# A change to a kernel

A Trainium2 kernel in Tile. Each change is traced through the code before it is run; then its result is given, and at the end why.

## The inputs

From the reference program:

~~~python
D_MODEL = 1024
BATCH = 1
SEQ = 1024
DEPTH = 2
F32 = jnp.float32
N_MIXERS = 4
GRID_W = 64
MEM_LEN = 256
NORM_EPS = 1e-6
ATT_HEADS = 16
ATT_KV_HEADS = 4
ATT_HEAD_DIM = D_MODEL // ATT_HEADS
ATT_Q_W = ATT_HEADS * ATT_HEAD_DIM
ATT_KV_W = ATT_KV_HEADS * ATT_HEAD_DIM
ROPE_THETA = 10000.0
WINDOW = 128
ATT_BLOCK = 128
NA_ROWS_MAX = 8
NA_COLS = 16
NA_QCOLS = 16
NA_KCOLS = NA_QCOLS + NA_COLS
X_HEADS = 4
X_HEAD_DIM = 128
X_W = X_HEADS * X_HEAD_DIM
HG_KEY_DIM = 128
HG_HEADS = D_MODEL // HG_KEY_DIM
HG_VAL_DIM = D_MODEL // HG_HEADS
HG_W = HG_HEADS * HG_KEY_DIM
HG_CHUNK = 16
SSM_INNER = 2 * D_MODEL
SSM_HEAD_DIM = 64
SSM_HEADS = SSM_INNER // SSM_HEAD_DIM
SSM_GROUPS = 8
SSM_HEADS_PER_GROUP = SSM_HEADS // SSM_GROUPS
SSM_STATE = 128
SSM_CONV = 5
SSM_CHUNK = 64
SSM_CONV_DIM = SSM_INNER + 2 * SSM_GROUPS * SSM_STATE
D_FF = 2816
FFN_CONV = 3
A_IN_W = ATT_Q_W + 2 * ATT_KV_W + X_W
B_IN_W = 5 * HG_W + X_W
D_IN_W = ATT_Q_W + 2 * ATT_KV_W + X_W
~~~

The reference program's inputs, by name, type and shape:

~~~text
x: float32 [1, 1024, 1024]
mem: float32 [1, 256, 1024]
norm_g: float32 [2, 4, 1024]
mem_norm_g: float32 [1024]
w_mem_kv: float32 [2, 1024, 1024]
a_w_in: float32 [1, 1024, 2048]
a_sink: float32 [1, 16]
a_w_out: float32 [1, 1536, 1024]
b_w_in: float32 [1, 1024, 5632]
b_lb_logits: float32 [2, 2, 1024]
b_norm_g: float32 [1, 1024]
b_w_out: float32 [1, 1536, 1024]
c_w_in: float32 [0, 1024, 6720]
c_conv_w: float32 [0, 5, 4096]
c_conv_b: float32 [0, 4096]
c_dt_bias: float32 [0, 2, 32]
c_a_log: float32 [0, 2, 32]
c_d: float32 [0, 32]
c_norm_g: float32 [0, 2048]
c_w_out: float32 [0, 2560, 1024]
d_w_in: float32 [0, 1024, 2048]
d_rpb: float32 [0, 16, 15, 31]
d_w_out: float32 [0, 1536, 1024]
ffn_w_in: float32 [2, 1024, 5632]
ffn_conv_w: float32 [2, 3, 2816]
ffn_conv_b: float32 [2, 2816]
ffn_w_out: float32 [2, 2816, 1024]
~~~

## The kernel

This version passes the check below. Parts that the changes do not touch are left out, as marked.

~~~python
import numpy as np
import concourse.bass as bass
import concourse.tile as tile
from concourse import mybir
F32 = mybir.dt.float32
F32R = mybir.dt.float32r
BF16 = mybir.dt.bfloat16
U8 = mybir.dt.uint8
AF = mybir.ActivationFunctionType
ALU = mybir.AluOpType
AX = mybir.AxisListType
PSUM = bass.MemoryType.PSUM
DRAM = bass.MemoryType.DRAM
P = 128
T = 1024
D = 1024
NT = T // P
KT = D // P
NF = 22
EPS = 1e-6
XSCALE = float(np.float32(128.0 ** -0.5))
NEG = -1e30
RING = 5
STAGE = 2
def build(tc, A, out, stop_after=None, dbg=None):
    nc = tc.nc
    act, dve, pool, pe = nc.scalar, nc.vector, nc.gpsimd, nc.tensor
    bc = lambda ap, shape: ap.to_broadcast(shape)
    dram = tc.alloc_tile_pool(name="dram", bufs=1, space=DRAM)
    oT = [dram.tile([12, P, T], F32, name=f"oT{l}") for l in range(2)]
    h1d = [dram.tile([T, D], F32, name=f"h1d{l}") for l in range(2)]
    h2d = dram.tile([T, D], F32, name="h2d")
    cp = tc.alloc_tile_pool(name="const", bufs=1)
    stg = tc.alloc_tile_pool(name="stage", bufs=STAGE)
    ring = tc.alloc_tile_pool(name="ring", bufs=RING)
    up = tc.alloc_tile_pool(name="uT", bufs=1)
    ident = cp.tile([P, P], F32, name="ident")
    nc.sync.dma_start(ident, A["ident"])
    nhalf = cp.tile([P, 8], F32, name="nhalf")
    pool.memset(nhalf, -0.5)
    uh = up.tile([P, KT, T], F32R, name="uh")
    ul = up.tile([P, KT, T], F32R, name="ul")
    def wunit(src, n=1024):
        st = stg.tile([P, 1024], F32, tag="st", name="st")
        h = ring.tile([P, 1024], F32R, tag="wh", name="wh")
        l = ring.tile([P, 1024], F32R, tag="wl", name="wl")
        nc.sync.dma_start(st[:, :n], src)
        act.copy(h[:, :n], st[:, :n])
        dve.tensor_tensor(l[:, :n], st[:, :n], h[:, :n].bitcast(F32), op=ALU.subtract)
        return h, l
    def mm3(o, ah, al, bh, bl, first, last):
        pe.matmul(o, ah, bh, start=first, stop=False)
        pe.matmul(o, ah, bl, start=False, stop=False)
        pe.matmul(o, al, bh, start=False, stop=last)
    def split(h, l, src):
        act.copy(h, src)
        dve.tensor_tensor(l, src, h.bitcast(F32), op=ALU.subtract)
    def rstd_of(pl, ss, n, count, tag):
        ms = pl.tile([P, n], F32, tag=tag + "ms", name=tag + "ms")
        dve.tensor_scalar(ms, ss, 1.0 / count, EPS, op0=ALU.mult, op1=ALU.add)
        rs = pl.tile([P, n], F32, tag=tag + "rs", name=tag + "rs")
        pool.tensor_tensor(rs, ms, nhalf[:, :n], op=ALU.pow)
        return rs
    def sumsq(pl, src, ss, tag="junk"):
        j = pl.tile([P, 1024], BF16, tag=tag, bufs=1, name=tag)
        n = src.shape[-1]
        act.activation(j[:, :n], src, AF.Square, accum_out=ss)
    def grow(pl, src_row, name):
        g = pl.tile([P, D], F32, tag=name, bufs=1, name=name)
        nc.sync.dma_start(g, src_row.to_broadcast([P, D]))
        return g
    def norm_T(pl, pst, src, g, dh, dl, t, tag="n"):
        ss = pl.tile([P, 1], F32, tag=tag + "ss", name=tag + "ss")
        sumsq(pl, src, ss)
        rs = rstd_of(pl, ss, 1, D, tag)
        u = pl.tile([P, D], F32, tag=tag + "u", name=tag + "u")
        dve.scalar_tensor_tensor(u, src, rs[:, 0:1], g, op0=ALU.mult, op1=ALU.mult)
        for b in range(2):
            ps = pst.tile([P, 4, P], F32, tag="pt", name="pt")
            for k in range(4):
                pe.transpose(ps[:, k, :], u[:, (4 * b + k) * P:(4 * b + k + 1) * P], ident)
            split(dh[:, 4 * b:4 * b + 4, t * P:(t + 1) * P],
                  dl[:, 4 * b:4 * b + 4, t * P:(t + 1) * P], ps)
    def memory_kv(l, kp, tp, pst, psb):
        mh = tp.tile([P, KT, 256], F32R, bufs=1, name="mh")
        ml = tp.tile([P, KT, 256], F32R, bufs=1, name="ml")
        g = grow(tp, A["mem_norm_g"], "gm")
        for t in range(2):
            mt = tp.tile([P, D], F32, tag="x", bufs=3, name="memt")
            nc.sync.dma_start(mt, A["mem"][t * P:(t + 1) * P, :])
            norm_T(tp, pst, mt, g, mh, ml, t)
        kmh = kp.tile([P, 4, 256], F32R, name="kmh")
        kml = kp.tile([P, 4, 256], F32R, name="kml")
        vmh = kp.tile([P, 2, 512], F32R, name="vmh")
        vml = kp.tile([P, 2, 512], F32R, name="vml")
        for h in range(4):
            wh, wl = wunit(A["wmk"][l, h])
            ps = psb.tile([P, 512], F32, tag="pb", name="pb")
            for k in range(KT):
                c = slice(k * P, (k + 1) * P)
                mm3(ps[:, :256], wh[:, c], wl[:, c], mh[:, k, :], ml[:, k, :], k == 0, k == KT - 1)
            split(kmh[:, h, :], kml[:, h, :], ps[:, :256])
        pv = [psb.tile([P, 512], F32, tag="pb", name="pb") for _ in range(2)]
        for u in range(4):
            wh, wl = wunit(A["wmv"][l, u])
            for i in range(2):
                k = 2 * u + i
                c = slice(i * 512, (i + 1) * 512)
                for t in range(2):
                    m = slice(t * P, (t + 1) * P)
                    mm3(pv[t], mh[:, k, m], ml[:, k, m], wh[:, c], wl[:, c], k == 0, k == KT - 1)
        for t in range(2):
            split(vmh[:, t, :], vml[:, t, :], pv[t])
        return kmh, kml, vmh, vml
    def cross(l, kv, wp, pst, psb):
        kmh, kml, vmh, vml = kv
        for h in range(4):
            wh, wl = wunit(A["wxq"][l, h])
            for b in range(2):
                ps = psb.tile([P, 512], F32, tag="pb", name="pb")
                for k in range(KT):
                    c = slice(k * P, (k + 1) * P)
                    m = slice(b * 512, (b + 1) * 512)
                    mm3(ps, wh[:, c], wl[:, c], uh[:, k, m], ul[:, k, m], k == 0, k == KT - 1)
                xh = wp.tile([P, 512], F32R, tag="xh", name="xh")
                xl = wp.tile([P, 512], F32R, tag="xl", name="xl")
                split(xh, xl, ps)
                pt = [wp.tile([P, 4, 256], F32, tag="xp", name="xp")]
                sums = wp.tile([P, 4], F32, tag="xsum", name="xsum")
                nm = wp.tile([P, 4], F32, tag="xnm", name="xnm")
                rd = wp.tile([P, 4], F32, tag="xrd", name="xrd")
                for i in range(2):
                    s = psb.tile([P, 2, 256], F32, tag="pb", name="pb")
                    for j in range(2):
                        m = slice((2 * i + j) * P, (2 * i + j + 1) * P)
                        mm3(s[:, j, :], xh[:, m], xl[:, m], kmh[:, h, :], kml[:, h, :], True, True)
                    e = slice(2 * i, 2 * i + 2)
                    dve.reduce_max(nm[:, e], s, axis=AX.X)
                    dve.tensor_scalar_mul(nm[:, e], nm[:, e], -XSCALE)
                    for j in range(2):
                        q = 2 * i + j
                        act.activation(pt[0][:, q, :], s[:, j, :], AF.Exp, bias=nm[:, q:q + 1],
                                       scale=XSCALE, accum_out=sums[:, q:q + 1])
                dve.reciprocal(rd, sums)
                for q in range(4):
                    pool.tensor_scalar_mul(pt[0][:, q, :], pt[0][:, q, :], rd[:, q:q + 1])
                po = psb.tile([P, 512], F32, tag="pb", name="pb")
                for m in range(2):
                    tp = pst.tile([P, 4, P], F32, tag="pt", name="pt")
                    for q in range(4):
                        pe.transpose(tp[:, q, :], pt[0][:, q, m * P:(m + 1) * P], ident)
                    ph = wp.tile([P, 512], F32R, tag="xph", name="xph")
                    pl = wp.tile([P, 512], F32R, tag="xpl", name="xpl")
                    split(ph, pl, tp.rearrange("p a b -> p (a b)"))
                    hd = slice(h * P, (h + 1) * P)
                    mm3(po, vmh[:, m, hd], vml[:, m, hd], ph, pl, m == 0, m == 1)
                ot = wp.tile([P, 512], F32, tag="xo", name="xo")
                act.copy(ot, po)
                nc.sync.dma_start(oT[l][8 + h, :, b * 512:(b + 1) * 512], ot)
    def window():
        ap_ = tc.alloc_tile_pool(name="attn", bufs=2, reuse_waits="tile")
        psp = tc.alloc_tile_pool(name="aps", bufs=1, space=PSUM, reuse_waits="tile")
        cos = ap_.tile([P, NT, 32], F32, bufs=1, name="cos")
        sin = ap_.tile([P, NT, 2, 32], F32, bufs=1, name="sin")
        wmask = ap_.tile([P, 384], F32, bufs=1, name="wmask")
        sk = ap_.tile([P, 16], F32, bufs=1, name="sk")
        sk8 = ap_.tile([P, 16], F32, bufs=1, name="sk8")
        nc.sync.dma_start(cos, A["cos"])
        nc.sync.dma_start(sin, A["sin"])
        nc.sync.dma_start(wmask, A["wmask"])
        nc.sync.dma_start(sk, A["a_sink"].to_broadcast([P, 16]))
        dve.tensor_scalar_mul(sk8, sk, 8.0)
        c4 = lambda ap: ap.rearrange("p (h a c) -> p h a c", a=2, c=32)
        def proj(g):
            us = [wunit(A["wqkv"][g, u], 768) for u in range(4)]
            qs = [ap_.tile([P, T], F32R, tag="qs", bufs=6, name="qs") for _ in range(4)]
            kh = ap_.tile([P, T], F32R, tag="kh", name="kh")
            kl = ap_.tile([P, T], F32R, tag="kl", name="kl")
            v = ap_.tile([P, NT, P], F32R, tag="v", name="v")
            for b in range(2):
                tps = None
                rqs = []
                for tt in range(4):
                    t = 4 * b + tt
                    ps = psp.tile([P, 384], F32, tag="pj", bufs=2, name="pj")
                    for k in range(KT):
                        wh, wl = us[k // 2]
                        c = slice((k % 2) * 384, (k % 2 + 1) * 384)
                        m = slice(t * P, (t + 1) * P)
                        mm3(ps, uh[:, k, m], ul[:, k, m], wh[:, c], wl[:, c], k == 0, k == KT - 1)
                    t1 = ap_.tile([P, 320], F32, tag="t1", name="t1")
                    t2 = ap_.tile([P, 320], F32, tag="t2", name="t2")
                    rq = ap_.tile([P, 384], F32, tag="rq", bufs=5, name="rq")
                    cb = bc(cos[:, t, :].unsqueeze(1).unsqueeze(1), [P, 5, 2, 32])
                    sb = bc(sin[:, t, :, :].unsqueeze(1), [P, 5, 2, 32])
                    dve.tensor_tensor(c4(t1), c4(ps[:, :320]), cb, op=ALU.mult)
                    dve.tensor_tensor(c4(t2), c4(ps[:, :320])[:, :, ::-1, :], sb, op=ALU.mult)
                    pool.tensor_tensor(rq[:, :320], t1, t2, op=ALU.add)
                    pool.tensor_tensor(rq[:, 320:], t1[:, 256:], t2[:, 256:], op=ALU.add)
                    act.copy(v[:, t, :64], ps[:, 320:])
                    dve.tensor_tensor(v[:, t, 64:], ps[:, 320:], v[:, t, :64].bitcast(F32), op=ALU.subtract)
                    rqs.append(rq)
                hs = slice(b * 512, (b + 1) * 512)
                for w in range(3):
                    tp = psp.tile([P, 4, P], F32, tag="pt", bufs=2, name="pt")
                    for tt in range(4):
                        pe.transpose(tp[:, tt, :], rqs[tt][:, w * P:(w + 1) * P], ident)
                    tp = tp.rearrange("p a b -> p (a b)")
                    if w == 2:
                        split(kh[:, hs], kl[:, hs], tp)
                    else:
                        lo, hi = slice(0, 64), slice(64, 128)
                        q0, q1 = qs[2 * w], qs[2 * w + 1]
                        act.copy(q0[lo, hs], tp[lo])
                        dve.tensor_tensor(q0[hi, hs], tp[lo], q0[lo, hs].bitcast(F32), op=ALU.subtract)
                        act.copy(q1[hi, hs], tp[hi])
                        dve.tensor_tensor(q1[lo, hs], tp[hi], q1[hi, hs].bitcast(F32), op=ALU.subtract)
            return qs, kh, kl, v
        def attend(g, qkv):
            qs, kh, kl, v = qkv
            for b in range(2):
                o = ap_.tile([64, 4, 512], F32, tag="o", bufs=1, name="o")
                for nn in range(4):
                    n = 4 * b + nn
                    lo, hi = max(n - 1, 0), min(n + 2, NT)
                    w = (hi - lo) * P
                    mo = (lo - (n - 1)) * P
                    sm = ap_.tile([P, 4, 384], F32, tag="sm", name="sm")
                    st = {x: ap_.tile([P, 4], F32, tag=x, name=x) for x in ("mx", "nm", "es", "su", "rd")}
                    for j in range(4):
                        s = psp.tile([P, 384], F32, tag="ps", bufs=2, name="ps")
                        m = slice(n * P, (n + 1) * P)
                        pe.matmul(s[:, :w], qs[j][:, m], kh[:, lo * P:hi * P], start=True, stop=False)
                        pe.matmul(s[:, :w], qs[j][:, m], kl[:, lo * P:hi * P], start=False, stop=True)
                        hd = 4 * g + j
                        dve.tensor_tensor_reduce(out=sm[:, j, :w], in0=s[:, :w], in1=wmask[:, mo:mo + w],
                                                 scale=1.0, scalar=sk8[:, hd:hd + 1], op0=ALU.add, op1=ALU.max,
                                                 accum_out=st["mx"][:, j:j + 1])
                    dve.tensor_scalar_mul(st["nm"], st["mx"], -0.125)
                    dve.tensor_tensor(st["es"], sk[:, 4 * g:4 * g + 4], st["nm"], op=ALU.add)
                    act.activation(st["es"], st["es"], AF.Exp)
                    for j in range(4):
                        act.activation(sm[:, j, :w], sm[:, j, :w], AF.Exp, bias=st["nm"][:, j:j + 1], scale=0.125,
                                       accum_out=st["su"][:, j:j + 1])
                    dve.tensor_tensor(st["su"], st["su"], st["es"], op=ALU.add)
                    dve.reciprocal(st["rd"], st["su"])
                    for j in range(4):
                        pool.tensor_scalar_mul(sm[:, j, :w], sm[:, j, :w], st["rd"][:, j:j + 1])
                    po = psp.tile([P, 4, P], F32, tag="po", bufs=2, name="po")
                    for c in range(hi - lo):
                        tp = psp.tile([P, 4, P], F32, tag="pt", bufs=2, name="pt")
                        for j in range(4):
                            pe.transpose(tp[:, j, :], sm[:, j, c * P:(c + 1) * P], ident)
                        ph = ap_.tile([P, 4, P], F32R, tag="ph", bufs=2, name="ph")
                        pl = ap_.tile([P, 4, P], F32R, tag="pl", bufs=2, name="pl")
                        split(ph, pl, tp)
                        pe.matmul(po, v[:, lo + c, :], ph, start=c == 0, stop=False)
                        pe.matmul(po, v[:, lo + c, :], pl, start=False, stop=c == hi - lo - 1)
                    ov = o[:, :, nn * P:(nn + 1) * P]
                    act.copy(ov, po[64:])
                    dve.tensor_tensor(ov, po[:64], ov, op=ALU.add)
                for hp in range(2):
                    nc.sync.dma_start(
                        oT[0][2 * g:2 * g + 2, hp * 64:(hp + 1) * 64, b * 512:(b + 1) * 512].rearrange("a d t -> d a t"),
                        o[:, hp::2, :])
        cur = proj(0)
        for g in range(4):
            attend(g, cur)
            if g < 3:
                cur = proj(g + 1)
        psp.release()
        ap_.release()
    def w_out(l, src, key):
        wp = tc.alloc_tile_pool(name=f"wo{l}", bufs=2, reuse_waits="tile")
        psp = tc.alloc_tile_pool(name=f"wops{l}", bufs=2, space=PSUM, reuse_waits="tile")
        g1 = grow(wp, A["norm_g"][l, 1:2, :], "g1")
        g2 = grow(wp, A["norm_g"][l, 2:3, :], "g2")
        y0 = wp.tile([P, NT, 512], F32, bufs=1, name="y0")
        for b in range(2):
            us = [wunit(A[key][b, u]) for u in range(6)] if RING >= 6 else None
            if us is None:
                us = []
                for u in range(6):
                    if u < RING:
                        us.append(wunit(A[key][b, u]))
                    else:
                        h = wp.tile([P, 1024], F32R, tag="xwh", bufs=1, name="xwh")
                        lo_ = wp.tile([P, 1024], F32R, tag="xwl", bufs=1, name="xwl")
                        st = stg.tile([P, 1024], F32, tag="st", name="st")
                        nc.sync.dma_start(st, A[key][b, u])
                        split(h, lo_, st)
                        us.append((h, lo_))
            for t in range(NT):
                ts_ = slice(t * P, (t + 1) * P)
                o = wp.tile([P, 12, P], F32, tag="o", bufs=1, name="o")
                nc.sync.dma_start(o, oT[l][:, :, ts_].rearrange("k p t -> p k t"))
                oh = wp.tile([P, 12, P], F32R, tag="oh", bufs=2, name="oh")
                ol = wp.tile([P, 12, P], F32R, tag="ol", bufs=2, name="ol")
                split(oh, ol, o)
                ps = psp.tile([P, 512], F32, tag="pb", bufs=4, name="pb")
                for k in range(12):
                    wh, wl = us[k // 2]
                    c = slice((k % 2) * 512, (k % 2 + 1) * 512)
                    mm3(ps, oh[:, k, :], ol[:, k, :], wh[:, c], wl[:, c], k == 0, k == 11)
                if b == 0:
                    act.copy(y0[:, t, :], ps)
                    continue
                x = wp.tile([P, D], F32, tag="x", bufs=1, name="x")
                nc.sync.dma_start(x, src[ts_, :])
                s2 = wp.tile([P, 2], F32, tag="s2", name="s2")
                sumsq(wp, y0[:, t, :], s2[:, 0:1])
                sumsq(wp, ps, s2[:, 1:2])
                ss = wp.tile([P, 1], F32, tag="ss1", name="ss1")
                dve.tensor_tensor(ss, s2[:, 0:1], s2[:, 1:2], op=ALU.add)
                rs = rstd_of(wp, ss, 1, D, "p")
                h1 = wp.tile([P, D], F32, tag="h1", bufs=2, name="h1")
# ... lines 317 to 323 left out
    def ffn(l, dst, gnext):
        fp = tc.alloc_tile_pool(name=f"ff{l}", bufs=2, reuse_waits="tile")
        psp = tc.alloc_tile_pool(name=f"ffps{l}", bufs=2, space=PSUM, reuse_waits="tile")
        cw = fp.tile([P, NF, 3], F32, bufs=1, name="cw")
        cb = fp.tile([P, NF], F32, bufs=1, name="cb")
        nc.sync.dma_start(cw, A["conv_w"][l])
        nc.sync.dma_start(cb, A["conv_b"][l])
        y = fp.tile([P, NT, D], F32, bufs=1, name="y")
        def first(f):
            wg, wu = wunit(A["ffw1"][l, 2 * f]), wunit(A["ffw1"][l, 2 * f + 1])
            pg = psp.tile([P, T], F32, tag="pgu", bufs=2, name="pg")
            pu = psp.tile([P, T], F32, tag="pgu", bufs=2, name="pu")
# ... lines 336 to 342 left out
            c = fp.tile([P, T], F32, tag="c", name="c")
# ... lines 344 to 348 left out
            hh = fp.tile([P, T], F32R, tag="hh", name="hh")
            hl = fp.tile([P, T], F32R, tag="hl", name="hl")
            split(hh, hl, c)
            return hh, hl
        def second(f, hid):
            hh, hl = hid
            wh, wl = wunit(A["ffw2"][l, f])
            for t in range(NT):
                m = slice(t * P, (t + 1) * P)
                for b in range(2):
                    c = slice(b * 512, (b + 1) * 512)
                    ps = psp.tile([P, 512], F32, tag="py", bufs=4, name="py")
# ... lines 361 to 371 left out
        np_ = tc.alloc_tile_pool(name=f"fn{l}", bufs=2, reuse_waits="tile")
        g3 = grow(np_, A["norm_g"][l, 3:4, :], "g3")
        g0 = grow(np_, A["norm_g"][l + 1, 0:1, :], "g0") if gnext else None
        for t in range(NT):
            ts_ = slice(t * P, (t + 1) * P)
            x = np_.tile([P, D], F32, tag="x", bufs=1, name="x")
            nc.sync.dma_start(x, h1d[l][ts_, :])
            ss = np_.tile([P, 1], F32, tag="ss1", name="ss1")
            sumsq(np_, y[:, t, :], ss)
# ... lines 381 to 383 left out
            dve.tensor_tensor(yt, yt, x, op=ALU.add)
            nc.sync.dma_start(dst[ts_, :], yt)
            if gnext:
                pst = PT(psp)
                norm_T(np_, pst, yt, g0, uh, ul, t)
        np_.release()
        psp.release()
        fp.release()
    class PT:
        def __init__(self, pl):
            self.pl = pl
        def tile(self, shape, dt, tag, name):
            return self.pl.tile(shape, dt, tag="py", bufs=4, name=name)
    def hgrn():
        l = 1
        wp = tc.alloc_tile_pool(name="hg", bufs=2, reuse_waits="tile")
        psp = tc.alloc_tile_pool(name="hgps", bufs=1, space=PSUM, reuse_waits="tile")
        one = lambda shape, name, dt=F32: wp.tile(shape, dt, bufs=1, name=name)
        lg = one([P, 2, 2, 8], "lg")
        nc.sync.dma_start(lg, A["lb_logits"])
        bng = one([P, 8], "bng")
        nc.sync.dma_start(bng, A["b_norm_g"])
        gm = [one([P, 512], f"gm{d}", U8) for d in range(2)]
        for d in range(2):
            gf = wp.tile([P, 512], F32, tag="E", bufs=4, name="gf")
            nc.sync.dma_start(gf, A["gmask"][d])
            dve.tensor_copy(gm[d], gf)
        smask = one([P, 512], "smask")
# ... lines 412 to 428 left out
        def proj(h):
            r = {"q": [], "s": [[], []]}
            us = [wunit(A["wvg"][h, u]) for u in range(2)]
            v = wp.tile([P, NT, P], F32, tag="v", name="v")
            gs = wp.tile([P, NT, P], F32, tag="gs", name="gs")
            for t2 in range(4):
                ps = psp.tile([P, 2, 2, P], F32, tag="pj", bufs=3, name="pj")
                for i in range(2):
                    m = slice((2 * t2 + i) * P, (2 * t2 + i + 1) * P)
                    for k in range(KT):
                        wh, wl = us[k // 4]
                        c = slice((k % 4) * 256, (k % 4 + 1) * 256)
                        mm3(ps[:, i, :, :].rearrange("p a b -> p (a b)"), uh[:, k, m], ul[:, k, m],
                            wh[:, c], wl[:, c], k == 0, k == KT - 1)
                e = slice(2 * t2, 2 * t2 + 2)
                act.activation(gs[:, e, :], ps[:, :, 1, :], AF.Sigmoid)
                dve.tensor_tensor(gs[:, e, :], ps[:, :, 1, :], gs[:, e, :], op=ALU.mult)
                dve.tensor_copy(v[:, e, :], ps[:, :, 0, :])
            r["v"], r["gs"] = v, gs
            us = [wunit(A["wqz"][h, u]) for u in range(3)]
            for b in range(2):
                for w in range(3):
                    ps = psp.tile([P, 512], F32, tag="pj", bufs=3, name="pj")
                    wh, wl = us[w]
                    m = slice(b * 512, (b + 1) * 512)
                    for k in range(KT):
                        c = slice(k * P, (k + 1) * P)
                        mm3(ps, wh[:, c], wl[:, c], uh[:, k, m], ul[:, k, m], k == 0, k == KT - 1)
                    if w == 0:
                        q = wp.tile([P, 512], F32, tag="q", bufs=3, name="q")
                        act.activation(q, ps, AF.Sigmoid)
                        dve.tensor_tensor(q, ps, q, op=ALU.mult)
                        r["q"].append(q)
                    else:
                        s = wp.tile([P, 512], F32, tag=f"s{w}", bufs=3, name="s")
                        act.activation(s, ps, AF.Sigmoid)
                        r["s"][w - 1].append(s)
            return r
        def direction(h, r, d, b, qin, S, first):
# ... lines 468 to 471 left out
            R = wp.tile([P, 512], F32, tag="R", bufs=2, name="R")
            B = wp.tile([P, 512], F32, tag="B", bufs=2, name="B")
            act.activation(R, k, AF.Ln)
            pool.tensor_scalar(k, k, -1.0, 1.0, op0=ALU.mult, op1=ALU.add)
            dve.tensor_tensor_scan(B[:, rev], smask, R[:, rev], 0.0, op0=ALU.mult, op1=ALU.add)
            def halves(x, n):
                x = x.rearrange("p (b a c) -> p b a c", a=2, c=n)
                return x[:, :, lt, :], x[:, :, er, :]
            def E():
                return wp.tile([P, 512], F32, tag="E", bufs=4, name="E")
# ... lines 482 to 484 left out
            pa = psp.tile([P, 4, P], F32, tag="pa", bufs=2, name="pa")
# ... lines 486 to 496 left out
            for c in range(4):
                cs = slice(c * P, (c + 1) * P)
                pe.matmul(pa[:, c, :], E2[:, cs], E1[:, cs], start=True, stop=True)
            def step(n):
                Bl, Be = halves(B, n)
                Rl, Re = halves(R, n)
                e = 0 if d else n - 1
                nb = 512 // (2 * n)
                dve.tensor_tensor(Re, Re, bc(Bl[:, :, e:e + 1], [P, nb, n]), op=ALU.add)
                dve.tensor_tensor(Bl, Bl, bc(Be[:, :, e:e + 1], [P, nb, n]), op=ALU.add)
            for n in (32, 64):
                step(n // 2)
                G = E()
# ... lines 510 to 526 left out
            EB, ER = E(), E()
            act.activation(EB, B, AF.Exp)
            act.activation(ER, R, AF.Exp)
            dec = wp.tile([P, 4], F32, tag="dec", bufs=2, name="dec")
# ... lines 531 to 537 left out
            tp = psp.tile([P, 4, P], F32, tag="pt", bufs=1, name="pt")
            for c in range(4):
                pe.transpose(tp[:, c, :], ER[:, c * P:(c + 1) * P], ident)
            kT = wp.tile([P, 4, P], F32, tag="kT", bufs=2, name="kT")
            act.copy(kT, tp)
            pu = psp.tile([P, 4, P], F32, tag="pu", bufs=1, name="pu")
# ... lines 544 to 555 left out
        def head(h, r):
            qin = [wp.tile([P, T], F32, tag=f"qin{d}", bufs=1, name="qin") for d in range(2)]
            S = [wp.tile([P, NT, P], F32, tag=f"S{d}", bufs=1, name="S") for d in range(2)]
            for d, b in ((0, 0), (1, 1), (0, 1), (1, 0)):
                direction(h, r, d, b, qin[d], S[d], False)
            for b in (1, 0):
                bs = slice(4 * b, 4 * b + 4)
                As = wp.tile([P, 4, P], F32, tag="As", bufs=2, name="As")
                pool.tensor_tensor(As, Am[0][:, bs, :], Am[1][:, bs, :], op=ALU.add)
                po = psp.tile([P, 4, P], F32, tag="po", bufs=1, name="po")
                ss = wp.tile([P, 4], F32, tag="oss", name="oss")
# ... lines 567 to 579 left out
                on = wp.tile([P, 4, P], F32, tag="on", bufs=1, name="on")
# ... lines 581 to 583 left out
                tp = psp.tile([P, 4, P], F32, tag="pt", bufs=1, name="pt")
                for c in range(4):
                    pe.transpose(tp[:, c, :], on[:, c, :], ident)
                ot = wp.tile([P, 4, P], F32, tag="ot", bufs=2, name="ot")
                act.activation(ot, tp, AF.Identity, scale=bng[:, h:h + 1])
                nc.sync.dma_start(oT[1][h, :, b * 512:(b + 1) * 512], ot.rearrange("p c t -> p (c t)"))
        cur = proj(0)
        for h in range(8):
            head(h, cur)
            if h < 7:
                cur = proj(h + 1)
        psp.release()
        wp.release()
    def mem_phase(l, norm_first):
        kp = tc.alloc_tile_pool(name=f"kv{l}", bufs=1, reuse_waits="tile")
        psp = tc.alloc_tile_pool(name=f"mps{l}", bufs=2, space=PSUM, reuse_waits="tile")
        psb = tc.alloc_tile_pool(name=f"mpb{l}", bufs=6, space=PSUM, reuse_waits="tile")
        tp = tc.alloc_tile_pool(name=f"mt{l}", bufs=2, reuse_waits="tile")
        if norm_first:
            g = grow(tp, A["norm_g"][0, 0:1, :], "g0")
            for t in range(NT):
                x = tp.tile([P, D], F32, tag="x", bufs=3, name="x")
                nc.sync.dma_start(x, A["x"][t * P:(t + 1) * P, :])
                norm_T(tp, psp, x, g, uh, ul, t)
        kv = memory_kv(l, kp, tp, psp, psb)
        tp.release()
        wp = tc.alloc_tile_pool(name=f"cx{l}", bufs=2, reuse_waits="tile")
        cross(l, kv, wp, psp, psb)
        wp.release()
        psb.release()
        psp.release()
        kp.release()
    phases = [
        ("mem0", lambda: mem_phase(0, True)),
        ("win", window),
        ("wo0", lambda: w_out(0, A["x"], "wout0")),
        ("ffn0", lambda: ffn(0, h2d, True)),
        ("mem1", lambda: mem_phase(1, False)),
        ("hgrn", hgrn),
        ("wo1", lambda: w_out(1, h2d, "wout1")),
        ("ffn1", lambda: ffn(1, out, False)),
    ]
    for name, f in phases:
# ... lines 627 to 633 left out
def prepare(i):
    c = np.ascontiguousarray
    f = {k: np.asarray(v) for k, v in i.items()}
    L = 2
    def units(w, cols):
        n = w.shape[1] // cols
        return c(w.reshape(8, P, n, cols).transpose(2, 1, 0, 3))
# ... lines 641 to 678 left out
    inv = (np.float32(10000.0) ** (-np.arange(32, dtype=np.float32) / np.float32(32))).astype(np.float32)
    ang = (np.arange(T, dtype=np.float32)[:, None] * inv[None, :]).astype(np.float32)
    co, si = np.cos(ang).astype(np.float32), np.sin(ang).astype(np.float32)
    a["cos"] = c(co.reshape(NT, P, 32).transpose(1, 0, 2))
    a["sin"] = c(np.stack([-si, si], 1).reshape(NT, P, 2, 32).transpose(1, 0, 2, 3))
    q, j = np.arange(P)[:, None], np.arange(384)[None, :]
    a["wmask"] = np.where((j >= q) & (j <= q + 256), 0.0, NEG).astype(np.float32)
    s, t = np.arange(P)[:, None], np.arange(P)[None, :]
    a["gmask"] = np.stack([np.tile((s <= t).astype(np.float32), (1, 4)), np.tile((s >= t).astype(np.float32), (1, 4))])
    return {k: c(v) for k, v in a.items()}
def kernel(**inputs):
    import concourse.bacc as _bacc
    from concourse.bass_utils import run_bass_kernel_spmd as _run
    arrays = prepare(inputs)
    nc = _bacc.Bacc("TRN2", target_bir_lowering=False, num_devices=1)
    aps = {k: nc.dram_tensor(f"in_{k}_dram", v.shape, mybir.dt.from_np(v.dtype), kind="ExternalInput").ap()
           for k, v in arrays.items()}
    out = nc.dram_tensor("out_0_dram", (T, D), F32, kind="ExternalOutput").ap()
    with tile.TileContext(nc) as tc:
        build(tc, aps, out)
    r = _run(nc, [{f"in_{k}_dram": v for k, v in arrays.items()}], core_ids=[0])
    return r.results[0]["out_0_dram"].reshape(1, T, D)
~~~

## The check

Each version is built for the chip and then run in the instruction-level simulator with its race detector on. The run must end, and the outputs must be finite and agree with the reference within bounds. A version can fail by a data race, a semaphore race, a deadlock, NaN or inf, wrong values, a read of memory that it has not written, or a refusal by the build. The simulator fills memory that was never written with NaN and refuses most reads of bytes that still belong to an earlier tile. Tile gives a tile its slot at its first write; tiles of one tag take their slots in the order in which the code first writes them, while other ready work may be reordered; a deadlock over slots is found when the kernel is built. The race detector takes semaphore waits and drains, with what follows from them, as order. Queue order serves between TensorE's matmuls and transposes, except in the row-tile case below; on another engine it does not order a compute instruction's write after an earlier compute instruction's read, whatever the distance. It also counts as data races, when nothing orders them, two engines on one PSUM bank and 32-partition quadrant, reads included; two matmuls from different row tiles of one tiling mode into one bank and quadrant; and two Pool instructions in which different Q7 cores both read or both write the same 16 partitions, the cores being counted from each operand's start partition. A wait on an engine's compute instruction covers its earlier compute instructions. Most reads of SBUF or PSUM bytes last written under another tensor's name are refused, padding included.

## Change 1, to the kernel above

~~~diff
--- before.py
+++ after.py
@@ -20,8 +20,9 @@
 EPS = 1e-6
 XSCALE = float(np.float32(128.0 ** -0.5))
 NEG = -1e30
-RING = 5
+RING = 4
 STAGE = 2
+QS = 10
 def build(tc, A, out, stop_after=None, dbg=None):
     nc = tc.nc
     act, dve, pool, pe = nc.scalar, nc.vector, nc.gpsimd, nc.tensor
@@ -81,6 +82,7 @@
                 pe.transpose(ps[:, k, :], u[:, (4 * b + k) * P:(4 * b + k + 1) * P], ident)
             split(dh[:, 4 * b:4 * b + 4, t * P:(t + 1) * P],
                   dl[:, 4 * b:4 * b + 4, t * P:(t + 1) * P], ps)
+    kvd = [dram.tile([4, P, 2, 256], F32, name=f"kvd{l}") for l in range(2)]
     def memory_kv(l, kp, tp, pst, psb):
         mh = tp.tile([P, KT, 256], F32R, bufs=1, name="mh")
         ml = tp.tile([P, KT, 256], F32R, bufs=1, name="ml")
@@ -89,17 +91,15 @@
             mt = tp.tile([P, D], F32, tag="x", bufs=3, name="memt")
             nc.sync.dma_start(mt, A["mem"][t * P:(t + 1) * P, :])
             norm_T(tp, pst, mt, g, mh, ml, t)
-        kmh = kp.tile([P, 4, 256], F32R, name="kmh")
-        kml = kp.tile([P, 4, 256], F32R, name="kml")
-        vmh = kp.tile([P, 2, 512], F32R, name="vmh")
-        vml = kp.tile([P, 2, 512], F32R, name="vml")
+        km = kp.tile([P, 4, 256], F32, name="km")
+        vm = kp.tile([P, 2, 512], F32, name="vm")
         for h in range(4):
             wh, wl = wunit(A["wmk"][l, h])
             ps = psb.tile([P, 512], F32, tag="pb", name="pb")
             for k in range(KT):
                 c = slice(k * P, (k + 1) * P)
                 mm3(ps[:, :256], wh[:, c], wl[:, c], mh[:, k, :], ml[:, k, :], k == 0, k == KT - 1)
-            split(kmh[:, h, :], kml[:, h, :], ps[:, :256])
+            act.copy(km[:, h, :], ps[:, :256])
         pv = [psb.tile([P, 512], F32, tag="pb", name="pb") for _ in range(2)]
         for u in range(4):
             wh, wl = wunit(A["wmv"][l, u])
@@ -110,53 +110,59 @@
                     m = slice(t * P, (t + 1) * P)
                     mm3(pv[t], mh[:, k, m], ml[:, k, m], wh[:, c], wl[:, c], k == 0, k == KT - 1)
         for t in range(2):
-            split(vmh[:, t, :], vml[:, t, :], pv[t])
-        return kmh, kml, vmh, vml
-    def cross(l, kv, wp, pst, psb):
-        kmh, kml, vmh, vml = kv
-        for h in range(4):
-            wh, wl = wunit(A["wxq"][l, h])
-            for b in range(2):
-                ps = psb.tile([P, 512], F32, tag="pb", name="pb")
-                for k in range(KT):
-                    c = slice(k * P, (k + 1) * P)
-                    m = slice(b * 512, (b + 1) * 512)
-                    mm3(ps, wh[:, c], wl[:, c], uh[:, k, m], ul[:, k, m], k == 0, k == KT - 1)
-                xh = wp.tile([P, 512], F32R, tag="xh", name="xh")
-                xl = wp.tile([P, 512], F32R, tag="xl", name="xl")
-                split(xh, xl, ps)
-                pt = [wp.tile([P, 4, 256], F32, tag="xp", name="xp")]
-                sums = wp.tile([P, 4], F32, tag="xsum", name="xsum")
-                nm = wp.tile([P, 4], F32, tag="xnm", name="xnm")
-                rd = wp.tile([P, 4], F32, tag="xrd", name="xrd")
-                for i in range(2):
-                    s = psb.tile([P, 2, 256], F32, tag="pb", name="pb")
-                    for j in range(2):
-                        m = slice((2 * i + j) * P, (2 * i + j + 1) * P)
-                        mm3(s[:, j, :], xh[:, m], xl[:, m], kmh[:, h, :], kml[:, h, :], True, True)
-                    e = slice(2 * i, 2 * i + 2)
-                    dve.reduce_max(nm[:, e], s, axis=AX.X)
-                    dve.tensor_scalar_mul(nm[:, e], nm[:, e], -XSCALE)
-                    for j in range(2):
-                        q = 2 * i + j
-                        act.activation(pt[0][:, q, :], s[:, j, :], AF.Exp, bias=nm[:, q:q + 1],
-                                       scale=XSCALE, accum_out=sums[:, q:q + 1])
-                dve.reciprocal(rd, sums)
-                for q in range(4):
-                    pool.tensor_scalar_mul(pt[0][:, q, :], pt[0][:, q, :], rd[:, q:q + 1])
-                po = psb.tile([P, 512], F32, tag="pb", name="pb")
-                for m in range(2):
-                    tp = pst.tile([P, 4, P], F32, tag="pt", name="pt")
-                    for q in range(4):
-                        pe.transpose(tp[:, q, :], pt[0][:, q, m * P:(m + 1) * P], ident)
-                    ph = wp.tile([P, 512], F32R, tag="xph", name="xph")
-                    pl = wp.tile([P, 512], F32R, tag="xpl", name="xpl")
-                    split(ph, pl, tp.rearrange("p a b -> p (a b)"))
-                    hd = slice(h * P, (h + 1) * P)
-                    mm3(po, vmh[:, m, hd], vml[:, m, hd], ph, pl, m == 0, m == 1)
-                ot = wp.tile([P, 512], F32, tag="xo", name="xo")
-                act.copy(ot, po)
-                nc.sync.dma_start(oT[l][8 + h, :, b * 512:(b + 1) * 512], ot)
+            act.copy(vm[:, t, :], pv[t])
+        nc.sync.dma_start(kvd[l][:, :, 0, :].rearrange("h p m -> p h m"), km)
+        for t in range(2):
+            nc.sync.dma_start(kvd[l][:, :, 1, t * P:(t + 1) * P].rearrange("h p d -> p h d"),
+                              vm[:, t, :].rearrange("p (h d) -> p h d", h=4))
+    def cross_head(l, h, wp):
+        kv = wp.tile([P, 2, 256], F32, tag="kv", bufs=1, name="kv")
+        kvh = wp.tile([P, 2, 256], F32R, tag="kvh", bufs=1, name="kvh")
+        kvl = wp.tile([P, 2, 256], F32R, tag="kvl", bufs=1, name="kvl")
+        nc.sync.dma_start(kv, kvd[l][h])
+        split(kvh, kvl, kv)
+        return *wunit(A["wxq"][l, h]), kvh, kvl
+    def cross_unit(l, h, b, head, wp, psp, tags):
+        wh, wl, kvh, kvl = head
+        ps = psp.tile([P, 512], F32, tag=tags["pj"][0], bufs=tags["pj"][1], name="pj")
+        for k in range(KT):
+            c = slice(k * P, (k + 1) * P)
+            m = slice(b * 512, (b + 1) * 512)
+            mm3(ps, wh[:, c], wl[:, c], uh[:, k, m], ul[:, k, m], k == 0, k == KT - 1)
+        xh = wp.tile([P, 512], F32R, tag="xh", bufs=1, name="xh")
+        xl = wp.tile([P, 512], F32R, tag="xl", bufs=1, name="xl")
+        split(xh, xl, ps)
+        p = wp.tile([P, 4, 256], F32, tag="sm", name="xp")
+        st = {x: wp.tile([P, 4], F32, tag=x, name=x) for x in ("nm", "su", "rd")}
+        for i in range(2):
+            s = psp.tile([P, 2, 256], F32, tag=tags["ps"][0], bufs=tags["ps"][1], name="ps")
+            for j in range(2):
+                m = slice((2 * i + j) * P, (2 * i + j + 1) * P)
+                mm3(s[:, j, :], xh[:, m], xl[:, m], kvh[:, 0, :], kvl[:, 0, :], True, True)
+            e = slice(2 * i, 2 * i + 2)
+            dve.reduce_max(st["nm"][:, e], s, axis=AX.X)
+            dve.tensor_scalar_mul(st["nm"][:, e], st["nm"][:, e], -XSCALE)
+            for j in range(2):
+                q = 2 * i + j
+                act.activation(p[:, q, :], s[:, j, :], AF.Exp, bias=st["nm"][:, q:q + 1],
+                               scale=XSCALE, accum_out=st["su"][:, q:q + 1])
+        dve.reciprocal(st["rd"], st["su"])
+        for q in range(4):
+            dve.tensor_scalar_mul(p[:, q, :], p[:, q, :], st["rd"][:, q:q + 1])
+        po = psp.tile([P, 512], F32, tag=tags["po"][0], bufs=tags["po"][1], name="po")
+        for m in range(2):
+            tp = psp.tile([P, 4, P], F32, tag=tags["pt"][0], bufs=tags["pt"][1], name="pt")
+            for q in range(4):
+                pe.transpose(tp[:, q, :], p[:, q, m * P:(m + 1) * P], ident)
+            ph = wp.tile([P, 4, P], F32R, tag="ph", name="ph")
+            pl = wp.tile([P, 4, P], F32R, tag="pl", name="pl")
+            split(ph, pl, tp)
+            f2 = lambda x: x.rearrange("p a b -> p (a b)")
+            hd = slice(m * P, (m + 1) * P)
+            mm3(po, kvh[:, 1, hd], kvl[:, 1, hd], f2(ph), f2(pl), m == 0, m == 1)
+        ot = wp.tile([P, 512], F32, tag="xo", bufs=1, name="xo")
+        act.copy(ot, po)
+        nc.sync.dma_start(oT[l][8 + h, :, b * 512:(b + 1) * 512], ot)
     def window():
         ap_ = tc.alloc_tile_pool(name="attn", bufs=2, reuse_waits="tile")
         psp = tc.alloc_tile_pool(name="aps", bufs=1, space=PSUM, reuse_waits="tile")
@@ -171,9 +177,13 @@
         nc.sync.dma_start(sk, A["a_sink"].to_broadcast([P, 16]))
         dve.tensor_scalar_mul(sk8, sk, 8.0)
         c4 = lambda ap: ap.rearrange("p (h a c) -> p h a c", a=2, c=32)
+        tags = {"pj": ("pj", 2), "ps": ("ps", 2), "pt": ("pt", 2), "po": ("po", 1)}
+        xhead = [None]
+        units = [(h, b) for h in range(4) for b in range(2)]
+        XU = [(0, 1), (0, 1), (1, 1), (2, 2)]
         def proj(g):
             us = [wunit(A["wqkv"][g, u], 768) for u in range(4)]
-            qs = [ap_.tile([P, T], F32R, tag="qs", bufs=6, name="qs") for _ in range(4)]
+            qs = [[None] * 2 for _ in range(4)]
             kh = ap_.tile([P, T], F32R, tag="kh", name="kh")
             kl = ap_.tile([P, T], F32R, tag="kl", name="kl")
             v = ap_.tile([P, NT, P], F32R, tag="v", name="v")
@@ -202,7 +212,7 @@
                     rqs.append(rq)
                 hs = slice(b * 512, (b + 1) * 512)
                 for w in range(3):
-                    tp = psp.tile([P, 4, P], F32, tag="pt", bufs=2, name="pt")
+                    tp = psp.tile([P, 4, P], F32, tag="ptq", bufs=1, name="ptq")
                     for tt in range(4):
                         pe.transpose(tp[:, tt, :], rqs[tt][:, w * P:(w + 1) * P], ident)
                     tp = tp.rearrange("p a b -> p (a b)")
@@ -210,17 +220,19 @@
                         split(kh[:, hs], kl[:, hs], tp)
                     else:
                         lo, hi = slice(0, 64), slice(64, 128)
-                        q0, q1 = qs[2 * w], qs[2 * w + 1]
-                        act.copy(q0[lo, hs], tp[lo])
-                        dve.tensor_tensor(q0[hi, hs], tp[lo], q0[lo, hs].bitcast(F32), op=ALU.subtract)
-                        act.copy(q1[hi, hs], tp[hi])
-                        dve.tensor_tensor(q1[lo, hs], tp[hi], q1[hi, hs].bitcast(F32), op=ALU.subtract)
+                        q0, q1 = [ap_.tile([P, 512], F32R, tag="qs", bufs=QS, name="qs") for _ in range(2)]
+                        qs[2 * w][b], qs[2 * w + 1][b] = q0, q1
+                        act.copy(q0[lo], tp[lo])
+                        dve.tensor_tensor(q0[hi], tp[lo], q0[lo].bitcast(F32), op=ALU.subtract)
+                        act.copy(q1[hi], tp[hi])
+                        dve.tensor_tensor(q1[lo], tp[hi], q1[hi].bitcast(F32), op=ALU.subtract)
             return qs, kh, kl, v
         def attend(g, qkv):
             qs, kh, kl, v = qkv
             for b in range(2):
-                o = ap_.tile([64, 4, 512], F32, tag="o", bufs=1, name="o")
                 for nn in range(4):
+                    if nn % 2 == 0:
+                        o = ap_.tile([64, 4, 256], F32, tag="o", bufs=2, name="o")
                     n = 4 * b + nn
                     lo, hi = max(n - 1, 0), min(n + 2, NT)
                     w = (hi - lo) * P
@@ -229,9 +241,9 @@
                     st = {x: ap_.tile([P, 4], F32, tag=x, name=x) for x in ("mx", "nm", "es", "su", "rd")}
                     for j in range(4):
                         s = psp.tile([P, 384], F32, tag="ps", bufs=2, name="ps")
-                        m = slice(n * P, (n + 1) * P)
-                        pe.matmul(s[:, :w], qs[j][:, m], kh[:, lo * P:hi * P], start=True, stop=False)
-                        pe.matmul(s[:, :w], qs[j][:, m], kl[:, lo * P:hi * P], start=False, stop=True)
+                        m = slice(nn * P, (nn + 1) * P)
+                        pe.matmul(s[:, :w], qs[j][b][:, m], kh[:, lo * P:hi * P], start=True, stop=False)
+                        pe.matmul(s[:, :w], qs[j][b][:, m], kl[:, lo * P:hi * P], start=False, stop=True)
                         hd = 4 * g + j
                         dve.tensor_tensor_reduce(out=sm[:, j, :w], in0=s[:, :w], in1=wmask[:, mo:mo + w],
                                                  scale=1.0, scalar=sk8[:, hd:hd + 1], op0=ALU.add, op1=ALU.max,
@@ -245,8 +257,8 @@
                     dve.tensor_tensor(st["su"], st["su"], st["es"], op=ALU.add)
                     dve.reciprocal(st["rd"], st["su"])
                     for j in range(4):
-                        pool.tensor_scalar_mul(sm[:, j, :w], sm[:, j, :w], st["rd"][:, j:j + 1])
-                    po = psp.tile([P, 4, P], F32, tag="po", bufs=2, name="po")
+                        dve.tensor_scalar_mul(sm[:, j, :w], sm[:, j, :w], st["rd"][:, j:j + 1])
+                    po = psp.tile([P, 4, P], F32, tag="po", bufs=1, name="po")
                     for c in range(hi - lo):
                         tp = psp.tile([P, 4, P], F32, tag="pt", bufs=2, name="pt")
                         for j in range(4):
@@ -256,13 +268,20 @@
                         split(ph, pl, tp)
                         pe.matmul(po, v[:, lo + c, :], ph, start=c == 0, stop=False)
                         pe.matmul(po, v[:, lo + c, :], pl, start=False, stop=c == hi - lo - 1)
-                    ov = o[:, :, nn * P:(nn + 1) * P]
+                    ov = o[:, :, (nn % 2) * P:(nn % 2 + 1) * P]
                     act.copy(ov, po[64:])
                     dve.tensor_tensor(ov, po[:64], ov, op=ALU.add)
-                for hp in range(2):
-                    nc.sync.dma_start(
-                        oT[0][2 * g:2 * g + 2, hp * 64:(hp + 1) * 64, b * 512:(b + 1) * 512].rearrange("a d t -> d a t"),
-                        o[:, hp::2, :])
+                    if nn % 2 == 1:
+                        ts_ = slice((n - 1) * P, (n + 1) * P)
+                        for hp in range(2):
+                            nc.sync.dma_start(
+                                oT[0][2 * g:2 * g + 2, hp * 64:(hp + 1) * 64, ts_].rearrange("a d t -> d a t"),
+                                o[:, hp::2, :])
+                for _ in range(XU[g][b]):
+                    xh_, xb_ = units.pop(0)
+                    if xb_ == 0:
+                        xhead[0] = cross_head(0, xh_, ap_)
+                    cross_unit(0, xh_, xb_, xhead[0], ap_, psp, tags)
         cur = proj(0)
         for g in range(4):
             attend(g, cur)
@@ -284,8 +303,8 @@
                     if u < RING:
                         us.append(wunit(A[key][b, u]))
                     else:
-                        h = wp.tile([P, 1024], F32R, tag="xwh", bufs=1, name="xwh")
-                        lo_ = wp.tile([P, 1024], F32R, tag="xwl", bufs=1, name="xwl")
+                        h = wp.tile([P, 1024], F32R, tag="xwh", bufs=6 - RING, name="xwh")
+                        lo_ = wp.tile([P, 1024], F32R, tag="xwl", bufs=6 - RING, name="xwl")
                         st = stg.tile([P, 1024], F32, tag="st", name="st")
                         nc.sync.dma_start(st, A[key][b, u])
                         split(h, lo_, st)
@@ -389,6 +408,11 @@
         np_.release()
         psp.release()
         fp.release()
+    class Both:
+        def __init__(self, a, b):
+            self.a, self.b = a, b
+        def tile(self, shape, dt, tag, bufs, name):
+            return (self.a if tag == "pt" else self.b).tile(shape, dt, tag=tag, bufs=bufs, name=name)
     class PT:
         def __init__(self, pl):
             self.pl = pl
@@ -597,7 +621,7 @@
     def mem_phase(l, norm_first):
         kp = tc.alloc_tile_pool(name=f"kv{l}", bufs=1, reuse_waits="tile")
         psp = tc.alloc_tile_pool(name=f"mps{l}", bufs=2, space=PSUM, reuse_waits="tile")
-        psb = tc.alloc_tile_pool(name=f"mpb{l}", bufs=6, space=PSUM, reuse_waits="tile")
+        psb = tc.alloc_tile_pool(name=f"mpb{l}", bufs=2, space=PSUM, reuse_waits="tile")
         tp = tc.alloc_tile_pool(name=f"mt{l}", bufs=2, reuse_waits="tile")
         if norm_first:
             g = grow(tp, A["norm_g"][0, 0:1, :], "g0")
@@ -605,11 +629,16 @@
                 x = tp.tile([P, D], F32, tag="x", bufs=3, name="x")
                 nc.sync.dma_start(x, A["x"][t * P:(t + 1) * P, :])
                 norm_T(tp, psp, x, g, uh, ul, t)
-        kv = memory_kv(l, kp, tp, psp, psb)
+        memory_kv(l, kp, tp, psp, psb)
         tp.release()
-        wp = tc.alloc_tile_pool(name=f"cx{l}", bufs=2, reuse_waits="tile")
-        cross(l, kv, wp, psp, psb)
-        wp.release()
+        if l:
+            wp = tc.alloc_tile_pool(name=f"cx{l}", bufs=2, reuse_waits="tile")
+            tags = {"pj": ("pb", 2), "ps": ("psc", 2), "pt": ("pt", 2), "po": ("po", 2)}
+            for h in range(4):
+                hd = cross_head(l, h, wp)
+                for b in range(2):
+                    cross_unit(l, h, b, hd, wp, Both(psp, psb), tags)
+            wp.release()
         psb.release()
         psp.release()
         kp.release()
@@ -694,7 +723,7 @@
     aps = {k: nc.dram_tensor(f"in_{k}_dram", v.shape, mybir.dt.from_np(v.dtype), kind="ExternalInput").ap()
            for k, v in arrays.items()}
     out = nc.dram_tensor("out_0_dram", (T, D), F32, kind="ExternalOutput").ap()
-    with tile.TileContext(nc) as tc:
+    with tile.TileContext(nc, schedule_with_timeline_sim=True) as tc:
         build(tc, aps, out)
     r = _run(nc, [{f"in_{k}_dram": v for k, v in arrays.items()}], core_ids=[0])
     return r.results[0]["out_0_dram"].reshape(1, T, D)
~~~

### Trace

1. The hunks, in order.
   - `RING` 5→4; new `QS = 10`. `ring` tags `wh` and `wl` lose one slot each.
   - New DRAM tiles `kvd[l]`, `[4, P, 2, 256]`.
   - `memory_kv`: `km` and `vm` in plain F32, stored to `kvd` by three DMAs; nothing is returned.
   - `cross` becomes `cross_head` (loads and splits `kv`, one `wunit`) and `cross_unit` (tags `pj`/`ps`/`pt`/`po` from a table, `sm`, `nm`, `su`, `rd`, `ph`, `pl`, `xh`, `xl`, `xo`).
   - `window`: `tags`, `units`, `XU`; `qs` in half tiles `[P, 512]`; new PSUM tag `ptq`; `po` to one buffer; `o` to `[64, 4, 256]`, two buffers; scaling moved from Pool to VectorE; cross units run at the end of each `b`.
   - `w_out`: `xwh`/`xwl` get `6 - RING` = 2 buffers.
   - New class `Both`; `mem_phase` with `psb` bufs=2, cross only for `l` = 1.
   - `TileContext` gets `schedule_with_timeline_sim=True`.

2. The `kvd` layout. `km[:, h, :]` holds head dims on partitions and 256 memory tokens; it goes to `kvd[l][:, :, 0, :]`. `vm[:, t, :]` holds tokens on partitions and 4×128 columns, and goes to columns `t * P:(t + 1) * P` of half 1. `cross_head` reads `kvd[l][h]`, `[128, 2, 256]`, all of it written: 256 columns in half 0, 2×128 in half 1. `kvh[:, 1, m*128:...]` is then tokens of block m by the head's dims, which is the old `vmh[:, m, hd]`. The values match. Tile tracks the DRAM tile, so the load follows the stores.

3. PSUM in `window`. `pj` 2, `ptq` 1, `ps` 2, `pt` 2, `po` 1 give 8 banks; every tile is at most 2048 bytes. In `mem_phase` `pt` 2 (in `psp`), `pb` 2, `psc` 2, `po` 2 give 8. The two `pv` tiles live together and `pb` has exactly two slots, while each earlier `ps` is freed by its `act.copy`. The banks suffice, and each tile has its own bank.

4. SBUF in `window`, in bytes, since it is near the limit.
   - Outside: `ident` 512, `nhalf` 32, `stage` 8192, `ring` 4×2×4096 = 32768, `uh`/`ul` 65536; together 107040.
   - `attn`: constants 1024 + 2048 + 1536 + 64 + 64 = 4736; `kh`, `kl`, `v` 24576; `qs` 20480; `t1`, `t2`, `rq` 12800; `sm` 12288; five small tags 320; `o` 8192; `ph`, `pl` 8192; `kv`, `kvh`, `kvl` 6144; `xh`, `xl`, `xo` 6144; together 103872.
   - The total is 210912. The Trainium skill's SBUF page gives about 208 KiB usable, 212992 bytes. It fits, with about 1,900 to spare.

5. The `qs` half tiles. One `proj` writes 8 (four per `b`), and `QS` is 10. `proj(1)` finds 2 free slots and needs the rest from `attend(0)`, which stands before it in the code and needs only `proj(0)`. No cycle arises here. The matmul reads `qs[j][b][:, m]` with `m` from `nn`, 0 to 3, so columns stay within 512. For `n` = 7 that is `b` = 1, `nn` = 3, columns 384:512, correct.

6. The output tile `o`. It is taken at `nn` 0 and 2, written at `(nn % 2) * P`, and stored at `nn` 1 and 3 with `ts_` from `(n - 1) * P` to `(n + 1) * P`. For `n` = 1 that is 0:256. Both halves are written before the store.

7. The unit schedule. `for _ in range(XU[g][b])` stands beside the `nn` loop, inside `b`. The counts are 0,1 / 0,1 / 1,1 / 2,2, which is 8, and `units` has 8. The pops come out as:
   - g=0, b=1: (0,0), with a new head 0;
   - g=1, b=1: (0,1), with the old head 0;
   - g=2: (1,0), then (1,1);
   - g=3: (2,0), (2,1), (3,0), (3,1).
   
   Head 0 is therefore in use on both sides of `proj(1)`, which runs after `attend(0)`.

8. What does head 0 hold meanwhile? `return *wunit(A["wxq"][l, h]), kvh, kvl` gives it one `wh` and one `wl` from `ring`. Unit (0,1) reads them in `mm3(ps, wh[:, c], wl[:, c], ...)`, so neither can be released before those matmuls. By count of `wh` tiles:
   - tiles 1 to 4: `proj(0)`, filling all four slots;
   - tile 5: head 0, in a slot freed by `proj(0)`;
   - tiles 6, 7, 8: `proj(1)`, `u` = 0, 1, 2, in the other three;
   - tile 9: `proj(1)`, `u` = 3, which needs a fifth live slot where `RING` = 4.

9. Can `proj(1)` give back one of tiles 6 to 8 first? Each row block `t` runs `wh, wl = us[k // 2]` for k 0 to 7, so all four units serve every `t` from 0 to 7. At `t` = 0 the matmuls stop at k = 6 for lack of tile 9, and tiles 6, 7, 8 are still needed for `t` = 1 to 7. None can be released.

10. Can unit (0,1) run ahead, since its inputs `uh`, `ul`, head 0 need nothing of `attend(1)`? Its first PSUM tile has tag `pj`, as `tags["pj"]` is `("pj", 2)`. Tiles of one tag are first written in code order, so it comes after the eight `pj` tiles of `proj(1)`. The first of those cannot complete without tile 9, and only two slots exist, so the later ones and the unit's own never get their first write. The circle closes: tile 9 waits for head 0's release, head 0 for unit (0,1), unit (0,1) for `pj`, `pj` for tile 9. It needs no particular timing; a different choice among free slots leaves five live tiles on four slots.

11. Remaining places. Head 1 is used by (1,0) and (1,1) with no `proj` between, and heads 2 and 3 likewise, so only `proj(1)` is caught. In `mem_phase(1)` each head's units are consecutive, and `Both.tile` accepts the keywords that `cross_unit` passes. `w_out` takes 4 ring units plus 2 spare ones, and `hgrn`'s `proj` takes 2, then 3, within four. The order of `first` and `second` in `ffn` is left out and not judged. VectorE's scaling of `sm` and `p` is SBUF to SBUF with a `[P, 1]` scalar, which is legal, and Tile supplies the waits.

12. Weighing. Layout, banks, bytes and indices hold on the printed lines. The ring of four cannot carry head 0 across `proj(1)`, on any schedule, and such a cycle over slots is found at build, before any simulated access. The forecast is a deadlock in `window` at the fourth `wqkv` unit of `proj(1)`.

Verdict before the run: it deadlocks (chance of passing: 4 in 100).

### Result

The version deadlocked.

~~~text
DeadlockException: Deadlock detected!
Tile kv_4336 (needed by I-4339, InstDMACopy from kernel.py::122) is waiting for a slot of tag 'kv' (without tag= or offset=, a tile's tag is its name) of pool 'attn' (bufs=1); all of that tag's slots are held by kv_3233.
Tile kvh_3234 (needed by I-3237, InstTensorCopy from kernel.py::57) is waiting for a slot of tag 'kvh' (without tag= or offset=, a tile's tag is its name) of pool 'attn' (bufs=1); all of that tag's slots are held by kvh_1495.
Tile st_2603 (needed by I-2606, InstDMACopy from kernel.py::48) is waiting for a slot of tag 'st' (without tag= or offset=, a tile's tag is its name) of pool 'stage' (bufs=2); all of that tag's slots are held by st_1612, st_2597.
Tile wh_1613 (needed by I-1616, InstTensorCopy from kernel.py::49) is waiting for a slot of tag 'wh' (without tag= or offset=, a tile's tag is its name) of pool 'ring' (bufs=4); all of that tag's slots are held by wh_1501, wh_1595, wh_1601, wh_1607.
Tile pj_1689 (needed by I-1690, InstMatmult from kernel.py::53) is waiting for a slot of tag 'pj' (without tag= or offset=, a tile's tag is its name) of pool 'aps' (bufs=2); all of that tag's slots are held by pj_1621, pj_1655.
If the tiles on a line above must be live at the same time, raise bufs= for their tag or give some of them another tag.
  line 726, in kernel: with tile.TileContext(nc, schedule_with_timeline_sim=True) as tc:
~~~

## Trying a fix

Steps 7 to 10 found this fault: head 0 spans `proj(1)`. Its `wh_1501` and `kvh_1495` stay held; `wh_1595`, `wh_1601`, `wh_1607` are that projection's first units, `wh_1613` its fourth. `pj_1621` and `pj_1655` block `pj_1689`. Both units of head 0 belong in one `attend`.

~~~diff
--- before.py
+++ after.py
@@ -181,5 +181,5 @@
         xhead = [None]
         units = [(h, b) for h in range(4) for b in range(2)]
-        XU = [(0, 1), (0, 1), (1, 1), (2, 2)]
+        XU = [(0, 0), (1, 1), (1, 1), (2, 2)]
         def proj(g):
             us = [wunit(A["wqkv"][g, u], 768) for u in range(4)]
~~~

The counts still sum to 8, and each head now begins and ends inside one `attend`. At every first write in code order, the older tiles of its tag have their last uses earlier, so four `wh` slots suffice for `proj`. Shapes, banks and the 210912 bytes stay as they were. The risks are a fault beyond the build, since nothing has yet been simulated with the new schedule, and the left-out lines. Chance of passing: 87 in 100.

The patched version passed the check.

The run confirms that four ring slots suffice once both units of head 0 stand in `attend(1)`, and that no second fault lay behind the cycle for the check; the patched version was not run on a chip. The patch cures the fault. It gives up the cross unit in `attend(0)` and its possible overlap there, and keeps the eight units and `RING = 4`. `QS`, `Both` and `kvd` were not tested alone. The sentence on first writes in the try is too broad: the four `wh` tiles of one `proj` are live together, so an older tile of the tag may still be in use. What holds is that, when a fifth `wh` tile would be needed, a tile whose last use stands earlier in the code can give up its slot.

## Why change 1 failed

The rule comes from the check: tiles of a tag are first written in code order, and a slot is not given before its holder is released. A tile kept across a stage therefore counts against `bufs` together with that stage's live tiles. Before the change `cross` ran whole in `mem_phase`, so no `wxq` weights were held across a `proj` call, and `RING` was 5.

On a chip. The build stops while the instructions are being ordered, so no program exists and nothing reaches a chip.

The trace in hindsight. Steps 7 to 10 decided it, and they hold. The counts hold when redone: 107040 + 103872 = 210912 bytes, eight banks, eight `pj` tiles per `proj`, eight units.

The failed run settles whether the unit could be scheduled ahead of `proj(1)`: it could not. The trace left `kvh` and `kv` (one buffer each) out of its chain; they are consequences. The order of `first` and `second` in `ffn` stands in left-out lines and was not judged; the patched version keeps those lines. It passed, so the runs show no second fault.

To carry over. When work that keeps a tile from a shared ring is split around another stage, count the kept tile together with that stage's simultaneously live tiles against `bufs`. Then check whether the work that would free it needs a slot of a tag that the blocked stage writes first.
